# A change to a kernel

A Trainium2 kernel in raw Bass. Each change is traced through the code before it is run; then its result is given, and at the end why.

## The inputs

From the reference program:

~~~python
D_MODEL = 1024
BATCH = 1
SEQ = 256
DEPTH = 1
CHUNK = 64
SG_BLOCK = 128
A_WIDTH = 1024
A_GROUPS = 8
A_GROUP_DIM = A_WIDTH // A_GROUPS
B_WIDTH = 1024
B_GROUPS = 8
CONV_WIDTH = 3
D_FF = 4 * D_MODEL
N_BRANCHES = 2
EPS = 1e-6
IN_COLS = 2 * A_WIDTH + 3 * B_WIDTH + N_BRANCHES * D_MODEL
DEPTH_2 = 2
Q_BLOCK = 128
ROPE_THETA = 500000.0
NORM_EPS = 1e-6
N_MIXERS = 2
DA_HEADS = 8
DA_HEAD_DIM = D_MODEL // (2 * DA_HEADS)
DA_ROT = DA_HEAD_DIM // 4
MLA_HEADS = 16
MLA_Q_RANK = 384
MLA_KV_RANK = 256
MLA_NOPE = 64
MLA_ROPE = 32
MLA_V = 64
FFN_HIDDEN = 2816
N_DA_LAYERS = (DEPTH_2 + N_MIXERS - 1) // N_MIXERS
N_MLA_LAYERS = DEPTH_2 // N_MIXERS
_drawn_inputs = setup_inputs
def setup_inputs(seed=0):
    out = dict(first_inputs(seed))
    for name, value in second_inputs(seed + 1).items():
        if name != "x":
            out[name + "_2"] = value
    return out
def setup_inputs(seed=0):
    import zlib
    import numpy as np
    out = dict(_drawn_inputs(seed))
    spreads = {}
    factors = {'b_gate': 8.0,
     'attn_norm_g_2': 5.714,
     'ffn_norm_g_2': 7.228,
     'da_lam_q1_2': 8.0,
     'da_lam_k1_2': 3.233,
     'da_lam_q2_2': 2.768,
     'da_subln_g_2': 7.923,
     'mla_q_norm_g_2': 25.026,
     'mla_kv_norm_g_2': 30.852,
     'ffn_conv_b_2': 6.789,
     'final_norm_g_2': 32.211}
    for name, (base, spread) in spreads.items():
        noise = np.random.default_rng([zlib.crc32(name.encode()), seed]).standard_normal(out[name].shape)
        drawn = base * np.exp(spread * noise) if base else spread * noise
        out[name] = __import__('jax').numpy.asarray(drawn.astype(out[name].dtype))
    for name, factor in factors.items():
        out[name] = (out[name] * factor).astype(out[name].dtype)
    return out
~~~

## The kernel

This version passes the check below. Parts that the changes do not touch are left out, as marked.

~~~python
from contextlib import ExitStack
import concourse.bass as bass
from concourse import mybir
import numpy as np
ALU = mybir.AluOpType
ACT = mybir.ActivationFunctionType
AX = mybir.AxisListType
F32 = mybir.dt.float32
F32R = mybir.dt.float32r
P = 128
SEQ = 256
TT = SEQ // P
D = 1024
KT = D // P
EPS = 1e-6
CHUNK = 64
MASKED = -3.0e38
A_GROUPS = 8
D_FF = 4 * D
# ... lines 20 to 26 left out
HEAD = NOPE + ROPE
THETA = 500000.0
RING = 4
# ... lines 30 to 32 left out
PAIR = 2 * P
# ... lines 34 to 36 left out
COL = {}
# ... lines 38 to 44 left out
VEC_AT = [sum(VEC_TILES[:k]) for k in range(6)]
# ... lines 46 to 62 left out
def uses(n, bank=None):
    bank = bank_of(n) if bank is None else bank
    return sum(1 for m in PLAIN if m < n and bank_of(m) == bank)
# ... lines 66 to 69 left out
def down_chunk(j, units):
    return 2 * j + 3 if j < units - 2 else units + j
def chunk_words(n):
    n0 = gated_stage(n)
    if n0 is not None:
        return D if is_down(n - n0) else KT * PAIR
    if n == N_MLA + 2:
        return KT * (Q_RANK + KV_RANK + ROPE - 2 * PAIR)
# ... lines 78 to 81 left out
    return next((n0 for n0 in (N_FFN0, N_FFN1) if n0 <= n < n0 + 2 * FB), None)
def raw_slot(n):
    n0 = gated_stage(n)
    return n % RAW if n0 is None else n % RAW + RAW * ((n - n0) % 4 // 2)
def loads(n):
    n0 = gated_stage(n)
# ... lines 88 to 94 left out
def constants():
    ident = np.eye(P, dtype=np.float32)
    rots, tables = [], []
    for rot, starts in ((DA_ROT, (0, DA_DIM)), (ROPE, (NOPE,))):
        half = rot // 2
# ... lines 100 to 104 left out
        for s in starts:
            for d in range(half):
                one, two = s + d, s + half + d
# ... lines 108 to 113 left out
    return np.ascontiguousarray(np.concatenate([ident] + rots + tables, axis=1))
# ... lines 115 to 132 left out
def build(nc, a, out):
    ctx = ExitStack()
    with ctx:
        def sb(name, shape, dt=F32, scope=ctx):
            return scope.enter_context(nc.sbuf_tensor(name, shape, dt))
        def sem(name):
            return ctx.enter_context(nc.semaphore(name))
        raw = sb("raw", [P, RAW, SLOT])
        whl = sb("whl", [P, RING, 2, SLOT], F32R)
        xT = sb("xT", [P, KT, SEQ])
        hT = sb("hT", [P, KT, 2, SEQ], F32R)
        hf = sb("hf", [P, KT, SEQ])
        lat = sb("lat", [P, 5, 2, SEQ], F32R)
        zT = lat[:, 0:4, :, :].rearrange("p (a b) h s -> p a b h s", a=2)
        const = sb("const", [P, CONST_COLS])
        ident = const[:, 0:P]
        rot_da, rot_mla = const[:, P:2 * P], const[:, 2 * P:3 * P]
        cos_da, sin_da, cos_mla, sin_mla = [const[:, 3 * P + SEQ * k:3 * P + SEQ * (k + 1)] for k in range(4)]
        ones = {w: sb(f"ones_{w}", [P, P]) for w in (D, Q_RANK, KV_RANK)}
# ... lines 152 to 161 left out
        vstat = sb("vstat", [P, 3, TT])
# ... lines 163 to 165 left out
        mT = sb("mT", [P, KT, 2, SEQ], F32R, base_m)
        base_m.close()
        base_one = ExitStack()
        mixed = hf
        vtok = sb("vtok", [P, TT, D], F32, base_one)
        wsT = sb("wsT", [P, A_GROUPS, P], F32, base_one)
        bsb = sb("bsb", [P, A_GROUPS, P], F32, base_one)
        aT = sb("aT", [P, KT, 2, SEQ], F32R, base_one)
        cT = sb("cT", [P, KT, 2, SEQ], F32R, base_one)
        base_one.close()
        base_start = ExitStack()
        sb("pad", [P, TT * D + 2 * A_GROUPS * P], F32, base_start)
# ... lines 178 to 180 left out
        x_rows = sb("x_rows", [P, TT, D], F32, base_start)
# ... lines 182 to 185 left out
        v_sb = sb("v_sb", [P, TT, D], F32, base_two)
# ... lines 187 to 193 left out
        otok = hf[:].rearrange("p a b -> p (a b)").rearrange("p (t d) -> p t d", t=TT)
        opair = hf[:].rearrange("p a b -> p (a b)").rearrange("p (t c b e) -> p t c b e", t=TT, c=4, b=2)
        bank = [ctx.enter_context(nc.psum_tensor(f"bank{i}", [P, 2, SEQ], F32)) for i in range(RING)]
        up = [ctx.enter_context(nc.psum_tensor(f"up{i}", [P, 2, SEQ], F32)) for i in range(2)]
        px = ctx.enter_context(nc.psum_tensor("px", [P, 2, SEQ], F32))
        py = ctx.enter_context(nc.psum_tensor("py", [P, 2, SEQ], F32))
# ... lines 200 to 202 left out
        chunk_used = sem("chunk_used")
        bank_free = [sem(f"bank_free{b}") for b in range(RING)]
        x_landed, ws_landed, vec_landed, const_landed, bsb_landed, lam_landed = [
            sem(s) for s in ("x_landed", "ws_landed", "vec_landed", "const_landed", "bsb_landed", "lam_landed")]
        x_turned, x_read = sem("x_turned"), sem("x_read")
        vec_turned, vec_read = sem("vec_turned"), sem("vec_read")
        ws_turned, ws_read = sem("ws_turned"), sem("ws_read")
        const_set = sem("const_set")
        lam_sum, lam_exp = sem("lam_sum"), sem("lam_exp")
        dve_step, act_step = sem("dve_step"), sem("act_step")
        sq_ready = sem("sq_ready")
        x_ready = sem("x_ready")
        ss_ready, mean_ready, std_ready = sem("ss_ready"), sem("mean_ready"), sem("std_ready")
        hf_ready, h_hi, h_ready = sem("hf_ready"), sem("h_hi"), sem("h_ready")
        v_sq, v_std, v_norm = sem("v_sq"), sem("v_std"), sem("v_norm")
        mix_done, mix_read = sem("mix_done"), sem("mix_read")
        a_f, a_hi, a_ready = sem("a_f"), sem("a_hi"), sem("a_ready")
# ... lines 220 to 226 stand in the diff
            sem(s) for s in ("score_done", "neg_max", "prob_ready", "attn_ready")]
        turn_done, turn_read, pv_done, o_ready = [sem(s) for s in ("turn_done", "turn_read", "pv_done", "o_ready")]
        osq_ready, ostd_ready, of_ready, o_turned, o_hi, om_ready = [
            sem(s) for s in ("osq_ready", "ostd_ready", "of_ready", "o_turned", "o_hi", "om_ready")]
        lat_sq, lat_mean, lat_std, lat_f, lat_hi, lat_ready = [
            sem(s) for s in ("lat_sq", "lat_mean", "lat_std", "lat_f", "lat_hi", "lat_ready")]
        kpe_rot, kpe_ready, kpe_spread = sem("kpe_rot"), sem("kpe_ready"), sem("kpe_spread")
        kv_done, k_read, v_read, ov_read = sem("kv_done"), sem("k_read"), sem("v_read"), sem("ov_read")
        y_ready, y_turned, y_read, y_stored = sem("y_ready"), sem("y_turned"), sem("y_read"), sem("y_stored")
        DA_SCALE, MLA_SCALE = DA_DIM ** -0.5, HEAD ** -0.5
        IN_U, IN_V, IN_BG, IN_CG, IN_XS, IN_GA, IN_GB = [D * k for k in range(7)]
        rope_chunks = [N_DA + 3 * (r // 2) + r % 2 for r in range(8)] + [N_UQ + c for c in range(8)]
        block = ctx.enter_context(nc.Block())
        LATENTS = (3, 4, 0, 1, 2)
# ... lines 241 to 246 stand in the diff
        @block.sync
        def _(sp):
            def k_major(w):
                return w.rearrange("(t p) c -> p t c", p=P)
            w_in = k_major(a["w_in"][0])
            w_pa, w_pb, w_out = k_major(a["w_proj_a"][0]), k_major(a["w_proj_b"][0]), k_major(a["w_out"][0])
            w_ff1, w_ff2 = k_major(a["w_ff1"][0]), k_major(a["w_ff2"][0])
            w_qkv, w_o = k_major(a["da_w_qkv_2"][0]), k_major(a["da_w_o_2"][0])
            w_mla, w_uq, w_ukv, w_o2 = [k_major(a[k][0]) for k in ("mla_w_in_2", "mla_w_uq_2", "mla_w_ukv_2",
                                                                   "mla_w_o_2")]
            def load(n, src, i=0):
                _, kts, cols = src.shape
                dst = landing(n)[:, 0:kts * cols].rearrange("p (t c) -> p t c", c=cols)
                sp.lower_ap_dma(src)
                slot_free(n, i)
                sp.dma_start(dst, src).then_inc(landed[raw_slot(n)], 16)
            def slot_free(n, i=0):
# ... lines 264 to 306 left out
            def load_ffn(n0, units, load_up, load_down):
                for j in range(3):
                    load_up(n0 + j, j)
                with sp.Fori(0, units // 2 - 2) as i:
# ... lines 311 to 314 left out
                load_down(n0 + 2 * units - 5, units - 4)
                load_up(n0 + 2 * units - 4, units - 1)
                for j in range(units - 3, units):
                    load_down(n0 + down_chunk(j, units), j)
# ... lines 319 to 327 left out
            for j in range(4):
                for s in range(3):
                    load(N_DA + 3 * j + s, w_qkv[:, :, s * D + j * PAIR:s * D + (j + 1) * PAIR])
            load_square(N_WO, w_o)
            for l, n0 in ((0, N_FFN0), (1, N_FFN1)):
                if l == 1:
# ... lines 334 to 336 left out
                    for c in range(2):
                        load(N_UKV + c, w_ukv[:, :, c * D:(c + 1) * D])
# ... lines 339 to 345 left out
            for t in range(TT):
                sp.wait_ge(y_read, 2 * (t + 1))
                sp.dma_start(out[0, t * P:(t + 1) * P, :], v_sb[:, t, :]).then_inc(y_stored, 16)
            sp.wait_ge(y_stored, 16 * TT)
        @block.tensor
        def _(pe):
            mm = nc.tensor.matmul
            def weight(n, part, cols, kt, c0, m):
                return whl[:, n % RING, part, kt * cols + c0:kt * cols + c0 + m]
            def hi_lo(act, kt):
                return act[:, kt, 0, :], act[:, kt, 1, :]
            def columns(dst, n, cols, kt, c0, m, act, start, stop):
                hi, lo = act
                mm(dst, weight(n, 0, cols, kt, c0, m), hi, start=start, stop=False, skip_group_check=True)
                mm(dst, weight(n, 0, cols, kt, c0, m), lo, start=False, stop=False, skip_group_check=True)
                return mm(dst, weight(n, 1, cols, kt, c0, m), hi, start=False, stop=stop, skip_group_check=True)
            def tokens(dst, n, w_hi, w_lo, act, t, start, stop):
                hi, lo = act[0][:, t * P:(t + 1) * P], act[1][:, t * P:(t + 1) * P]
                mm(dst, hi, w_hi, start=start, stop=False, skip_group_check=True)
                mm(dst, hi, w_lo, start=False, stop=False, skip_group_check=True)
                return mm(dst, lo, w_hi, start=False, stop=stop, skip_group_check=True)
            def take(n, i=0):
# ... lines 368 to 370 left out
                return bank[bank_of(n)]
            def project(n, src, i=0, cols=PAIR, blocks=((0, P), (P, P)), kts=KT, first=None, half=None):
                b = take(n, i) if half in (None, 0) else bank[bank_of(n)]
                order = [(j, kt) for j in range(len(blocks)) for kt in range(kts) if half in (None, j)]
                if first is not None:
                    order.sort(key=lambda at: at[1])
                for j, kt in order:
# ... lines 378 to 380 left out
                    last = columns(b[0:m, j, :], n, cols, kt, c0, m, hi_lo(src, kt),
                                   j == 0 and kt == 0, kt == kts - 1)
                if half in (None, 1):
                    last.then_inc(chunk_used, 1)
            def project_tokens(n, src, first=None, half=None):
                b = take(n) if half in (None, 0) else bank[bank_of(n)]
                order = [(t, kt) for t in range(TT) for kt in range(KT) if half in (None, t)]
                if first is not None:
                    order.sort(key=lambda at: at[1])
                for t, kt in order:
                    if first is not None and t == 0:
                        first(kt)
                    last = tokens(b[:, t, :], n, weight(n, 0, PAIR, kt, 0, PAIR), weight(n, 1, PAIR, kt, 0, PAIR),
                                  hi_lo(src, kt), t, t == 0 and kt == 0, kt == KT - 1)
                if half in (None, 1):
                    last.then_inc(chunk_used, 1)
            def h_tile(k):
                return lambda kt: pe.wait_ge(h_ready, KT * k + kt + 1)
            def mean(k):
                pe.wait_ge(ss_ready, k + 1)
                mm(px[:, 0, :], ones[D][:], ss[:, 0, :], start=True, stop=False)
                mm(px[:, 0, :], ones[D][:], ss[:, 1, :], start=False, stop=False)
                pe.wait_ge(sq_ready, 4 * k + 4)
                mm(px[:, 0, :], ones[D][:], sq[2][:, 0, :], start=False, stop=False)
                mm(px[:, 0, :], ones[D][:], sq[2][:, 1, :], start=False, stop=True).then_inc(mean_ready, 1)
            pe.wait_ge(x_landed, 16)
            pe.wait_ge(const_landed, 16)
            for b in range(KT // 2):
                for k in range(2):
                    for t in range(TT):
                        last = nc.tensor.transpose(bank[b][:, k, t * P:(t + 1) * P],
                                                   x_rows[:, t, (2 * b + k) * P:(2 * b + k + 1) * P], ident)
                last.then_inc(x_turned, 1)
            pe.wait_ge(vec_landed, 16 * (len(VEC_ROWS) + 6))
            pyf = py[:].rearrange("p a b -> p (a b)")
            for v, rows in enumerate(VEC_TILES):
                last = nc.tensor.transpose(pyf[:, VEC_AT[v]:VEC_AT[v] + rows], vec_rows[0:rows, v, :],
                                           ident[0:rows, 0:rows])
            last.then_inc(vec_turned, 1)
# ... lines 420 to 422 left out
            for g in range(A_GROUPS):
                last = nc.tensor.transpose(up[g // 4][:, (g % 4) // 2, (g % 2) * P:(g % 2 + 1) * P],
                                           ws_rows[:, g, :], ident)
                if g % 4 == 3:
                    last.then_inc(ws_turned, 1)
# ... lines 428 to 436 left out
            def mix_tokens():
                pe.wait_ge(v_norm, TT)
                pe.wait_ge(ws_read, 4)
                for g in range(A_GROUPS):
                    if g >= 4 and g % 2 == 0:
                        pe.wait_ge(mix_read, g - 2)
                    for t in range(TT):
                        last = mm(up[g // 2 % 2][:, g % 2, t * P:(t + 1) * P], vtok[:, t, g * P:(g + 1) * P],
                                  wsT[:, g, :], start=True, stop=True)
                    if g % 2 == 1:
                        last.then_inc(mix_done, 1)
# ... lines 448 to 461 left out
            def ffn(l, n0, units, kts, k):
                f = ffs[l]
                def up_unit(j, m, q, i=0, first=None):
                    n = n0 + m
                    pe.wait_ge(lo_ready, i * RING + (n + 1))
                    if not (isinstance(j, int) and j < 2):
                        pe.wait_ge(f["up_read"], j - 1)
                    order = [(b, kt) for b in range(2) for kt in range(KT)]
                    if first is not None:
                        order.sort(key=lambda at: at[1])
                    for b, kt in order:
                        if first is not None and b == 0:
                            first(kt)
                        last = columns(up[q][:, b, :], n, PAIR, kt, b * P, P, hi_lo(hT, kt),
                                       b == 0 and kt == 0, kt == KT - 1)
                    last.then_inc(chunk_used, 1)
                def down_unit(j, m, q, i=0):
                    n = n0 + m
                    pe.wait_ge(lo_ready, i * RING + (n + 1))
# ... lines 481 to 494 stand in the diff
                down_unit(0, 3, 0)
                up_unit(3, 4, 1)
                down_unit(1, 5, 1)
                up_unit(4, 6, 0)
                with pe.Fori(1, units // 2 - 2) as i:
                    down_unit(i * 2, 3, 0, i)
                    up_unit(i * 2 + 3, 4, 1, i)
                    down_unit(i * 2 + 1, 5, 1, i)
                    up_unit(i * 2 + 4, 6, 0, i)
                down_unit(units - 4, 2 * units - 5, 0)
# ... lines 505 to 510 stand in the diff
            mean(2)
            mean(3)
            def rotate(r, rot, rows):
                n = rope_chunks[r]
                pe.wait_ge(bank_free[bank_of(n)], uses(n) + 1)
                if r > 0:
                    pe.wait_ge(rope_done, r)
                mm(bank[2][0:rows, :, :], rot[0:rows, 0:rows], t_dve[0:rows, r % 2, :, :],
                   start=True, stop=True).then_inc(rot_done, 1)
            pxf = px[:].rearrange("p a b -> p (a b)")
            def turn(weights, g):
                if g > 0:
                    pe.wait_ge(turn_read, g)
                for s in range(3):
                    last = nc.tensor.transpose(pxf[:, s * P:(s + 1) * P], weights[:, s * P:(s + 1) * P], ident)
                last.then_inc(turn_done, 1)
# ... lines 527 to 533 left out
            def scores(banks, q, k):
                for b, qc, kc in zip(banks, q, k):
                    dst = b[:].rearrange("p a b -> p (a b)")
                    mm(dst[:, 0:P], qc[:, 0:P], kc[:, 0:P], start=True, stop=True)
                    last = mm(dst[:, P:3 * P], qc[:, P:], kc, start=True, stop=True)
                last.then_inc(score_done, 1)
# ... lines 540 to 558 left out
            def da_outputs(c):
# ... lines 560 to 562 left out
                for b in range(2):
                    for t in range(TT):
                        last = nc.tensor.transpose(bank[3 - c % 2][:, b, t * P:(t + 1) * P], opair[:, t, c, b, :], ident)
                last.then_inc(o_turned, 1)
            for j in range(5):
                n, one, proj, att = N_DA + 3 * j, 2 * j - 2, j < 4, j >= 1
                if proj:
                    project(n, hT, first=h_tile(2) if j == 0 else None, half=None if j == 0 else 0)
# ... lines 571 to 576 left out
                if proj and j > 0:
                    project(n, hT, half=1)
                if proj:
                    project(n + 1, hT, half=0)
# ... lines 581 to 584 left out
                if proj:
                    project(n + 1, hT, half=1)
# ... lines 587 to 591 left out
                if proj:
                    project_tokens(n + 2, hT, half=0)
# ... lines 594 to 596 left out
                if proj:
                    project_tokens(n + 2, hT, half=1)
# ... lines 599 to 616 left out
            for dst, w, blocks in ((px[:, 0, :], Q_RANK, (0, 1, 2)), (px[:, 1, :], KV_RANK, (3, 4))):
                for blk in blocks:
                    last = mm(dst, ones[w][:], sq[blk // 2][:, blk % 2, :], start=blk == blocks[0],
                              stop=blk == blocks[-1])
            last.then_inc(lat_mean, 1)
            pe.wait_ge(bank_free[(N_MLA + 2) % RING], uses(N_MLA + 2) + 1)
            mm(py[0:HEAD, 0, :], rot_mla[0:HEAD, 0:HEAD], hf[0:HEAD, 5, :], start=True, stop=True).then_inc(kpe_rot, 1)
            pe.wait_ge(lat_ready, 2)
            for c in range(2):
                n = N_UKV + c
                pe.wait_ge(lo_ready, n + 1)
                for b in range(RING):
# ... lines 629 to 632 left out
                    for j in range(2):
                        for kt in range(2):
                            last = columns(bank[b][0:HEAD, j, :], n, D, kt, (2 * b + j) * P, HEAD,
                                           hi_lo(lat, 3 + kt), j == 0 and kt == 0, kt == 1)
                    last.then_inc(kv_done, 1)
                for t in range(TT):
# ... lines 639 to 642 left out
                    for kt in range(2):
                        w_hi, w_lo = [whl[:, n % RING, part, kt * D:(kt + 1) * D].rearrange(
                            "p (h s e) -> p h s e", s=2, e=MLA_V)[:, :, 1, :] for part in range(2)]
                        last = tokens(up[t][:], n, w_hi, w_lo, hi_lo(lat, 3 + kt), t, kt == 0, kt == 1)
                    if t == 0:
                        last.then_inc(kv_done, 1)
                    else:
                        last.then_inc(chunk_used, 1)
            def mla_scores(h):
# ... lines 652 to 654 left out
                scores([up[h % 2]], [q_sb[0:HEAD, h, :]], [k_sb[0:HEAD, h, :]])
# ... lines 656 to 662 left out
            def mla_outputs(blk):
                pe.wait_ge(ov_read, 2 * blk + 2)
                if blk > 0:
                    pe.wait_ge(om_ready, 4 + blk)
                for t in range(TT):
                    last = nc.tensor.transpose(bank[3][:, blk % 2, t * P:(t + 1) * P],
                                               otok[:, t, blk * P:(blk + 1) * P], ident)
                last.then_inc(o_turned, 1)
# ... lines 671 to 674 left out
            for c in range(12):
                n, s_one, w_one = N_UQ + c, 2 * (c - 2), 2 * (c - 3)
                proj, rot, sc, wt, ot = [lag <= c < 8 + lag for lag in range(5)]
                q_args = dict(cols=2 * HEAD, blocks=((0, HEAD), (HEAD, HEAD)), kts=Q_RANK // P)
                if proj:
                    project(n, lat, half=0, **q_args)
# ... lines 681 to 686 left out
                if proj:
                    project(n, lat, half=1, **q_args)
# ... lines 689 to 702 left out
            for t in range(TT):
                for half in range(2):
                    for k in range(4):
                        if t == 0:
                            pe.wait_ge(y_ready, 4 * half + k + 1)
                        last = nc.tensor.transpose(bank[2 * t + half][:, k // 2, k % 2 * P:(k % 2 + 1) * P],
                                                   hf[:, 4 * half + k, t * P:(t + 1) * P], ident)
                    last.then_inc(y_turned, 1)
        @block.scalar
        def _(act):
            step = Steps(act, act_step)
            fn = nc.scalar.activation
            def split_hi(n, i=0):
# ... lines 716 to 723 left out
                fn(whl[:, slot, 0, 0:w], landing(n)[:, 0:w], ACT.Copy).then_inc(hi_ready, 1)
            def squares(k, pair_ready):
                fn(eps[:, 1:2], eps[:, 0:1], ACT.Sqrt)
                for c in range(4):
                    pair_ready(c)
                    fn(ss[:] if c == 0 else sq[c - 1], xT[:, 2 * c:2 * c + 2, :],
                       ACT.Square).then_inc(sq_ready, 1)
            def deviation(k):
                act.wait_ge(mean_ready, k + 1)
                fn(std[:, 0, :], px[:, 0, :], ACT.Sqrt, bias=eps[:, 0:1]).then_inc(std_ready, 1)
            def round_h(k):
                for kt in range(KT):
                    act.wait_ge(hf_ready, KT * k + kt + 1)
                    fn(hT[:, kt, 0, :], hf[:, kt, :], ACT.Copy).then_inc(h_hi, 1)
# ... lines 738 to 746 left out
            fn(lam[:, 2:4], lam[:, 0:2], ACT.Exp).then_inc(lam_exp, 1)
            for c in range(4):
# ... lines 749 to 751 left out
                fn(vtok[:, :, c * PAIR:(c + 1) * PAIR], bank[c][:], ACT.Gelu).then_inc(bank_free[c], 1)
# ... lines 753 to 755 left out
            for t in range(TT):
                if t > 0:
                    act.wait_ge(v_sq, t)
                fn(t_flat, vtok[:, t, :], ACT.Square, accum_out=vstat[:, 0, t:t + 1]).then_inc(v_sq, 1)
            act.wait_ge(v_sq, TT)
            fn(vstat[:, 1, :], vstat[:, 0, :], ACT.Sqrt, bias=eps[:, 0:1], scale=1.0 / D).then_inc(v_std, 1)
            def mixer(i):
# ... lines 763 to 767 left out
                fn(t_act[:, 1, :, :], bank[0][:], ACT.Copy).then_inc(bank_free[0], 1)
# ... lines 769 to 771 left out
                fn(cT[:, bass.ds(i * 2, 2), 0, :], t_dve[:, 1, :, :], ACT.Copy).then_inc(c_hi, 1)
# ... lines 773 to 776 left out
                fn(t_act[:, 0, :, :], bank[3][:], ACT.Gelu).then_inc(bank_free[3], 1)
                act.wait_ge(a_f, i + 1)
                fn(aT[:, bass.ds(i * 2, 2), 0, :], t_dve[:, 0, :, :], ACT.Copy).then_inc(a_hi, 1)
# ... lines 780 to 782 left out
            with act.Fori(0, 4) as i:
                for s in range(4):
                    n = N_GATE + s
                    split_hi(n + LEAD, i)
                    if s % 2 == 0:
                        free_wait(n, i)
                        for b in range(2):
                            ins = fn(t_act[:, s // 2, b, :], bank[s][:, b, :], ACT.Sigmoid,
                                     bias=vcol[:, bass.ds(i * 2 + (COL["b_gate"] + KT * (s // 2) + b), 1)])
                        ins.then_inc(bank_free[s], 1)
                act.wait_ge(m_f, i + 1)
                fn(mT[:, bass.ds(i * 2, 2), 0, :], t_dve[:, 0, :, :], ACT.Copy).then_inc(m_hi, 1)
            def square_stage(n0, k):
                for c in range(4):
                    n = n0 + c
                    split_hi(n + LEAD)
                    if c == 0:
                        fn(eps[:, 1:2], eps[:, 0:1], ACT.Sqrt)
                    act.wait_ge(bank_free[n % RING], uses(n) + 1)
                    fn(ss[:] if c == 0 else sq[c - 1], xT[:, 2 * c:2 * c + 2, :],
                       ACT.Square).then_inc(sq_ready, 1)
                deviation(k)
            def ffn(l, n0, units, k):
                f = ffs[l]
                conv = lambda tap, b, j: vcol[:, bass.ds(j + (conv_col(l - 1, tap) + FB * b), 1)]
                def unit(j, m, i=0, ahead=None):
# ... lines 809 to 814 left out
                    if l == 0:
                        fn(t_act[:, q, :, :], up[q][:], ACT.Relu).then_inc(f["up_read"], 1)
                        split(0)
                        split(1)
                    else:
                        fn(conv_in[:, q, :, 2:], up[q][:], ACT.Copy)
                        for b in range(2):
                            ins = fn(conv_out[:, q, b, :], up[q][:, b, :], ACT.Identity, bias=conv(3, b, j),
# ... lines 823 to 826 left out
                        fn(t_act[:, q, 0, :], conv_out[:, q, 0, :], ACT.Silu).then_inc(f["silu"], 1)
# ... lines 828 to 830 left out
                        act.wait_ge(chunk_used, i * RING + (n0 + m + 2))
                    if l == 0:
                        fn(zT[:, q, :, 0, :], t_dve[:, q, :, :], ACT.Copy).then_inc(f["z_hi"], 1)
                    else:
                        fn(zT[:, q, 0, 0, :], t_dve[:, q, 0, :], ACT.Copy).then_inc(f["z_hi"], 1)
                split_hi(n0 + 2)
                unit(0, 0, ahead=(3,))
                unit(1, 1, ahead=(4,))
                unit(2, 2)
                passes = units // 2 - 2
                whole = passes if l == 0 else passes - 1
                with act.Fori(0, whole) as i:
                    unit(i * 2 + 3, 4, i)
                    unit(i * 2 + 4, 6, i)
                if whole < passes:
                    unit(whole * 2 + 3, 4, whole)
                    unit(whole * 2 + 4, 6, whole)
# ... lines 848 to 853 stand in the diff
            round_h(1)
            ffn(0, N_FF, FF_UNITS, 2)
            squares(3, lambda c: act.wait_ge(x_ready, 2 * c + 2))
            deviation(3)
            round_h(2)
            pxf = px[:].rearrange("p a b -> p (a b)")
            def exponentials(h, g, banks):
                act.wait_ge(neg_max, g + 1)
                if h >= 2:
                    if g < DA_HEADS:
                        act.wait_ge(attn_ready, g - 1)
                    else:
                        act.wait_ge(turn_done, g - 1)
                for c, b in enumerate(banks):
                    flat = b[:].rearrange("p a b -> p (a b)")
                    for t, cols in enumerate((slice(0, P), slice(P, 3 * P))):
                        k = 2 * c + t
                        ins = fn(prob[:, h % 2, c, cols], flat[:, cols], ACT.Exp, bias=stat[:, h % 4, k:k + 1],
                                 accum_out=stat[:, h % 4, 4 + k:5 + k])
                ins.then_inc(prob_ready, 1)
            def take_turned(g):
# ... lines 875 to 877 left out
                fn(attnT[:], pxf[:, 0:3 * P], ACT.Copy).then_inc(turn_read, 1)
            def output_squares(c):
                act.wait_ge(o_ready, c + 1)
                for t in range(TT):
                    for b in range(2):
                        k = 4 * c + 2 * t + b
                        ins = fn(t_act[:, t, b, 0:P], opair[:, t, c, b, :], ACT.Square,
                                 accum_out=ostat[:, 0, k:k + 1])
                ins.then_inc(osq_ready, 1)
            def output_deviation(c):
                act.wait_ge(osq_ready, c + 2)
                fn(ostat[:, 1, 4 * c:4 * c + 8], ostat[:, 0, 4 * c:4 * c + 8], ACT.Sqrt, bias=eps[:, 0:1],
                   scale=1.0 / (2 * DA_DIM)).then_inc(ostd_ready, 1)
            def round_outputs(c):
                act.wait_ge(o_turned, c + 1)
                fn(mT[:, 2 * c:2 * c + 2, 0, :], bank[3 - c % 2][:], ACT.Identity,
                   scale=subln[:, 0:1]).then_inc(o_hi, 1)
            for j in range(5):
                n, one, proj, att = N_DA + 3 * j, 2 * j - 2, j < 4, j >= 1
                if att:
                    free_wait(n - 1)
                    fn(v_sb[:, :, (j - 1) * PAIR:j * PAIR], bank[bank_of(n - 1)][:],
                       ACT.Copy).then_inc(bank_free[bank_of(n - 1)], 1)
# ... lines 901 to 932 left out
            for s in range(3):
# ... lines 934 to 936 left out
                if s < 2:
                    fn(sq[s], hf[:, 2 * s:2 * s + 2, :], ACT.Square).then_inc(lat_sq, 1)
                else:
                    fn(sq[2][:, 0, :], hf[:, 4, :], ACT.Square).then_inc(lat_sq, 1)
            act.wait_ge(lat_mean, 1)
            fn(std[:], px[:], ACT.Sqrt, bias=eps[:, 0:1]).then_inc(lat_std, 1)
            for at, k in enumerate(LATENTS):
                act.wait_ge(lat_f, at + 1)
                fn(lat[:, k, 0, :], hf[:, k, :], ACT.Copy).then_inc(lat_hi, 1)
            for c in range(2):
                split_hi(N_UKV + c + LEAD)
                for t in range(TT):
# ... lines 949 to 952 left out
                    fn(v_sb[:, t, c * 512:(c + 1) * 512].rearrange("p (a b) -> p a b", a=2), up[t][:],
                       ACT.Copy).then_inc(v_read, 1)
            for c in range(12):
# ... lines 956 to 959 left out
                for b in range(2):
                    if wt:
                        take_turned(DA_HEADS + w_one + b)
                    if sc:
                        exponentials(s_one + b, DA_HEADS + s_one + b, [up[b]])
                if ot:
                    act.wait_ge(o_turned, 4 + c - 4 + 1)
                    fn(mT[:, c - 4, 0, :], bank[3][:, c % 2, :], ACT.Copy).then_inc(o_hi, 1)
# ... lines 968 to 970 left out
            for g in range(4):
                t, half = g // 2, g % 2
                act.wait_ge(y_turned, g + 1)
                fn(v_sb[:, t, half * 512:(half + 1) * 512], bank[g][:].rearrange("p a b -> p (a b)"), ACT.Copy).then_inc(y_read, 1)
        @block.gpsimd
        def _(pool):
            pool.wait_ge(kpe_ready, 1)
            rows = slice(NOPE, HEAD)
            for h in range(MLA_HEADS):
                ins = nc.gpsimd.tensor_copy(k_sb[rows, h, :], hf[rows, 6, :])
            ins.then_inc(kpe_spread, 1)
        @block.vector
        def _(dve):
            step = Steps(dve, dve_step)
            tt, ts, stt, copy = (nc.vector.tensor_tensor, nc.vector.tensor_scalar, nc.vector.scalar_tensor_tensor,
                                 nc.vector.tensor_copy)
            def split_lo(n, i=0):
# ... lines 988 to 993 left out
                tt(whl[:, slot, 1, 0:w], landing(n)[:, 0:w], whl[:, slot, 0, 0:w].bitcast(F32),
                   ALU.subtract).then_inc(lo_ready, 1)
            def chunk_wait(n, i=0):
                dve.wait_ge(chunk_used, i * RING + (n + 1))
            def add_squares(k, c):
                dve.wait_ge(sq_ready, 4 * k + c + 1)
                ins = tt(ss[:], ss[:], sq[c - 1], ALU.add)
# ... lines 1001 to 1013 left out
            def normalise(name, k0, k):
                def lo(kt):
                    dve.wait_ge(h_hi, KT * k + kt + 1)
                    tt(hT[:, kt, 1, :], hf[:, kt, :], hT[:, kt, 0, :].bitcast(F32), ALU.subtract).then_inc(h_ready, 1)
                for kt in range(KT):
                    stt(hf[:, kt, :], xT[:, kt, :], gain(name, k0 + kt), rstd[:, 0, :], ALU.mult,
# ... lines 1020 to 1022 left out
                lo(KT - 1)
            nc.vector.memset(eps[:], EPS)
            for w in (D, Q_RANK, KV_RANK):
# ... lines 1026 to 1028 left out
            for b in range(KT // 2):
                dve.wait_ge(x_turned, b + 1)
                copy(xT[:, 2 * b:2 * b + 2, :], bank[b][:]).then_inc(x_read, 1)
            dve.wait_ge(vec_turned, 1)
            vec = step.mark(copy(vcol[:], py[:].rearrange("p a b -> p (a b)")[:, 0:VEC_COLS]))
# ... lines 1034 to 1040 left out
            for u in range(2):
                dve.wait_ge(ws_turned, u + 1)
                turned = up[u][:].rearrange("p a (b c) -> p (a b) c", c=P)
                copy(wsT[0:CHUNK, 4 * u:4 * u + 4, :], turned[0:CHUNK]).then_inc(ws_read, 1)
                copy(wsT[CHUNK:P, 4 * u:4 * u + 4, CHUNK:P], turned[CHUNK:P, :, CHUNK:P]).then_inc(ws_read, 1)
            dve.wait_ge(lam_landed, 64)
            for j in range(2):
                step.wait(step.mark(tt(lam_rows[:, 2 * j, :], lam_rows[:, 2 * j, :], lam_rows[:, 2 * j + 1, :], ALU.mult)))
                ins = nc.vector.tensor_reduce(lam[:, j:j + 1], lam_rows[:, 2 * j, :], AX.X, ALU.add)
# ... lines 1050 to 1055 left out
            step.wait(step.mark(tt(lam[:, 4:5], lam[:, 3:4], lam[:, 2:3], ALU.subtract)))
            ts(lam[:, 5:6], lam[:, 4:5], -LAMBDA_INIT, None, ALU.add)
            dve.wait_ge(v_std, 1)
            step.wait(step.mark(nc.vector.reciprocal(vstat[:, 2, :], vstat[:, 1, :])))
            for t in range(TT):
                ts(vtok[:, t, :], vtok[:, t, :], vstat[:, 2, t:t + 1], None, ALU.mult).then_inc(v_norm, 1)
            def mix_scale():
                dve.wait_ge(bsb_landed, 16)
                for g in range(A_GROUPS):
                    if g % 2 == 0:
                        dve.wait_ge(mix_done, g // 2 + 1)
                    rows = bsb[:, g:g + 1, :].broadcast_to([P, TT, P])
                    stt(mixed[:, g, :].rearrange("p (t i) -> p t i", t=TT),
                        up[g // 2 % 2][:, g % 2, :].rearrange("p (t i) -> p t i", t=TT),
                        gain("norm_v_g", g), rows, ALU.mult, ALU.add).then_inc(mix_read, 1)
            def convolve(q, b, col, bias=None):
                src, dst = conv_in[:, q, b, :], conv_out[:, q, b, :]
                if bias is None:
                    first = ts(dst, src[:, 2:], col(2), None, ALU.mult)
                else:
                    first = ts(dst, src[:, 2:], col(2), bias, ALU.mult, ALU.add)
                step.wait(step.mark(first))
                step.wait(step.mark(stt(dst, src[:, 1:SEQ + 1], col(1), dst, ALU.mult, ALU.add)))
                return stt(dst, src[:, 0:SEQ], col(0), dst, ALU.mult, ALU.add)
            def mixer(i, spatial=False):
# ... lines 1081 to 1083 left out
                chunk_wait(n + 1, i)
                dve.wait_ge(bank_free[0], i + (uses(n) + 1))
                own = i + (uses(n + 1) + 1)
                tt(conv_in[:, 0, :, 2:], bank[1][:], t_act[:, 1, :, :], ALU.mult).then_inc(bank_free[1], 1)
                dve.wait_ge(bank_free[1], own)
                for b in range(2):
                    col = lambda tap: vcol[:, bass.ds(i * 2 + (COL["conv_w"] + KT * tap + b), 1)]
                    step.wait(step.mark(convolve(0, b, col)))
                split_lo(n + 2 + LEAD, i)
                chunk_wait(n + 2, i)
                tt(t_dve[:, 1, :, :], conv_out[:, 0, :, :], bank[2][:], ALU.mult).then_inc(bank_free[2], 1)
# ... lines 1095 to 1099 left out
                tt(cT[:, bass.ds(i * 2, 2), 1, :], t_dve[:, 1, :, :], cT[:, bass.ds(i * 2, 2), 0, :].bitcast(F32),
# ... lines 1101 to 1104 left out
                tt(t_dve[:, 0, :, :], t_act[:, 0, :, :], mixed[:, bass.ds(i * 2, 2), :], ALU.mult).then_inc(a_f, 1)
                dve.wait_ge(a_hi, i + 1)
                tt(aT[:, bass.ds(i * 2, 2), 1, :], t_dve[:, 0, :, :], aT[:, bass.ds(i * 2, 2), 0, :].bitcast(F32),
# ... lines 1108 to 1113 left out
            with dve.Fori(0, 4) as i:
                n = N_GATE
                for s in range(4):
                    split_lo(n + s + LEAD, i)
                    if s % 2 == 1:
                        chunk_wait(n + s, i)
                        dve.wait_ge(bank_free[s - 1], i + (uses(n + s - 1) + 1))
                        tt(conv_out[:, s // 2, :, :], bank[s][:], t_act[:, s // 2, :, :],
                           ALU.mult).then_inc(bank_free[s], 1)
                        dve.wait_ge(bank_free[s], i + (uses(n + s) + 1))
                tt(t_dve[:, 0, :, :], conv_out[:, 0, :, :], conv_out[:, 1, :, :], ALU.add).then_inc(m_f, 1)
                dve.wait_ge(m_hi, i + 1)
                tt(mT[:, bass.ds(i * 2, 2), 1, :], t_dve[:, 0, :, :], mT[:, bass.ds(i * 2, 2), 0, :].bitcast(F32),
                   ALU.subtract).then_inc(m_ready, 1)
            def square_stage(n0, k):
                for c in range(4):
                    n = n0 + c
                    split_lo(n + LEAD)
                    chunk_wait(n)
                    tt(xT[:, 2 * c:2 * c + 2, :], xT[:, 2 * c:2 * c + 2, :], bank[n % RING][:],
                       ALU.add).then_inc(bank_free[n % RING], 1)
                sum_squares(k)
                reciprocal_deviation(k)
            def ffn(l, n0, units, k):
                f = ffs[l]
                def unit(j, m, i=0, ahead=None):
# ... lines 1140 to 1145 left out
                    if l == 0:
                        tt(t_dve[:, q, :, :], t_act[:, q, :, :], t_act[:, q, :, :], ALU.mult).then_inc(f["z_f"], 1)
                        split(0)
                        split(1)
                        z_lo, z_f, z_hi = zT[:, q, :, 1, :], t_dve[:, q, :, :], zT[:, q, :, 0, :]
                    else:
                        def tap(t, b):
                            dst = conv_out[:, q, b, :]
                            return stt(dst, conv_in[:, q, b, t:SEQ + t],
                                       vcol[:, bass.ds(j + (conv_col(l - 1, t) + FB * b), 1)], dst, ALU.mult, ALU.add)
# ... lines 1156 to 1163 left out
                        tt(t_dve[:, q, 0, :], t_act[:, q, 0, :], conv_out[:, q, 1, :], ALU.mult).then_inc(f["z_f"], 1)
                        split(1)
                        z_lo, z_f, z_hi = zT[:, q, 0, 1, :], t_dve[:, q, 0, :], zT[:, q, 0, 0, :]
                    dve.wait_ge(f["z_hi"], j + 1)
                    tt(z_lo, z_f, z_hi.bitcast(F32), ALU.subtract).then_inc(f["z_ready"], 1)
                split_lo(n0 + 2)
                unit(0, 0, ahead=(3,))
                unit(1, 1, ahead=(4,))
                unit(2, 2)
                passes = units // 2 - 2
                whole = passes if l == 0 else passes - 1
                with dve.Fori(0, whole) as i:
                    step.enter(i, 0 if l == 0 else 6)
                    unit(i * 2 + 3, 4, i)
                    unit(i * 2 + 4, 6, i)
                step.leave(whole)
                if whole < passes:
                    unit(whole * 2 + 3, 4, whole)
                    unit(whole * 2 + 4, 6, whole)
# ... lines 1183 to 1195 stand in the diff
            normalise("norm_ff_g", 0, 1)
            ffn(0, N_FF, FF_UNITS, 2)
            for kt in range(KT):
                stt(xT[:, kt, :], xT[:, kt, :], gain("norm_final_g", kt), rstd[:, 0, :], ALU.mult,
                    ALU.mult).then_inc(x_ready, 1)
            sum_squares(3)
            reciprocal_deviation(3)
            normalise("attn_norm_g_2", 0, 2)
            def rope_start(r, rows, scale):
                n = rope_chunks[r]
                chunk_wait(n)
                ts(t_dve[0:rows, r % 2, :, :], bank[bank_of(n)][0:rows], scale, None,
                   ALU.mult).then_inc(bank_free[bank_of(n)], 1)
            def rope_finish(r, rows, cos, sin, dst):
                q, n = r % 2, rope_chunks[r]
                dve.wait_ge(bank_free[bank_of(n)], uses(n) + 1)
                if r > 0:
                    dve.wait_ge(rope_done, r)
                one = step.mark(tt(conv_out[0:rows, 0, :, :], t_dve[0:rows, q, :, :],
                                   cos[0:rows].unsqueeze(1).broadcast_to([rows, 2, SEQ]), ALU.mult))
                dve.wait_ge(rot_done, r + 1)
                two = step.mark(tt(conv_out[0:rows, 1, :, :], bank[2][0:rows],
                                   sin[0:rows].unsqueeze(1).broadcast_to([rows, 2, SEQ]), ALU.mult))
                step.wait(two)
                tt(dst, conv_out[0:rows, 0, :, :], conv_out[0:rows, 1, :, :], ALU.add).then_inc(rope_done, 1)
            def row_max(h, g, banks):
                dve.wait_ge(score_done, g + 1)
                for b in banks:
                    last = step.mark(nc.vector.memset(b[0:CHUNK, :, CHUNK:P], MASKED))
                step.wait(last)
                for c, b in enumerate(banks):
                    flat = b[:].rearrange("p a b -> p (a b)")
                    for t, cols in enumerate((slice(0, P), slice(P, 3 * P))):
                        k = 2 * c + t
                        ins = nc.vector.tensor_reduce(stat[:, h % 4, k:k + 1], flat[:, cols], AX.X, ALU.max,
                                                      negate=True)
                ins.then_inc(neg_max, 1)
            def weights(h):
# ... lines 1234 to 1244 left out
                for t, cols in enumerate(tiles):
                    ins = stt(attn[:, h % 2, cols], prob[:, h % 2, 1, cols], stat[:, q, 12 + t:13 + t],
                              attn[:, h % 2, cols], ALU.mult, ALU.add)
                ins.then_inc(attn_ready, 1)
            def take_outputs(c):
                dve.wait_ge(pv_done, 2 * c + 2)
                copy(opair[:, :, c], py[:].rearrange("p b (t e) -> p t b e", t=TT)).then_inc(o_ready, 1)
            def norm_outputs(c):
# ... lines 1253 to 1256 left out
                factor = ostat[:, 2, k].rearrange("p (t b) -> p t b", t=TT).unsqueeze(3).broadcast_to([P, TT, 2, P])
                tt(opair[:, :, c], opair[:, :, c], factor, ALU.mult).then_inc(of_ready, 1)
            def split_outputs(c):
                dve.wait_ge(o_hi, c + 1)
                stt(mT[:, 2 * c:2 * c + 2, 1, :], bank[3 - c % 2][:], subln[:, 0:1],
                    mT[:, 2 * c:2 * c + 2, 0, :].bitcast(F32), ALU.mult, ALU.subtract).then_inc(om_ready, 1)
            for j in range(5):
                n, one, proj, att = N_DA + 3 * j, 2 * j - 2, j < 4, j >= 1
                pair = slice(2 * j, 2 * j + 2)
# ... lines 1266 to 1276 left out
                if proj:
                    split_lo(n + 1 + LEAD)
                    rope_finish(2 * j, P, cos_da, sin_da, q_sb[:, pair, :])
# ... lines 1280 to 1301 left out
            normalise("attn_norm_g_2", KT, 4)
            for s in range(3):
                n = N_MLA + s
                split_lo(n + LEAD)
                chunk_wait(n)
                if s < 2:
                    copy(hf[:, 2 * s:2 * s + 2, :], bank[n % RING][:]).then_inc(bank_free[n % RING], 1)
                else:
                    step.mark(copy(hf[:, 4, :], bank[n % RING][:, 0, :]))
                    copy(hf[0:HEAD, 5, :], bank[n % RING][0:HEAD, 1, :]).then_inc(bank_free[n % RING], 1)
            dve.wait_ge(bank_free[(N_MLA + 2) % RING], uses(N_MLA + 2) + 1)
            rows = slice(NOPE, HEAD)
            step.mark(tt(hf[rows, 6, :], hf[rows, 5, :], cos_mla[rows], ALU.mult))
            dve.wait_ge(kpe_rot, 1)
            step.wait(step.mark(tt(hf[rows, 7, :], py[rows, 0, :], sin_mla[rows], ALU.mult)))
            tt(hf[rows, 6, :], hf[rows, 6, :], hf[rows, 7, :], ALU.add).then_inc(kpe_ready, 1)
            dve.wait_ge(lat_std, 1)
            step.wait(step.mark(nc.vector.reciprocal(rstd[:], std[:])))
            for k in LATENTS:
                name, row, half = ("mla_q_norm_g_2", k, 0) if k < 3 else ("mla_kv_norm_g_2", k - 3, 1)
                stt(hf[:, k, :], hf[:, k, :], gain(name, row), rstd[:, half, :], ALU.mult, ALU.mult).then_inc(lat_f, 1)
            for at, k in enumerate(LATENTS):
                dve.wait_ge(lat_hi, at + 1)
                tt(lat[:, k, 1, :], hf[:, k, :], lat[:, k, 0, :].bitcast(F32), ALU.subtract).then_inc(lat_ready, 1)
            for c in range(2):
                split_lo(N_UKV + c + LEAD)
                for b in range(RING):
                    dve.wait_ge(kv_done, 5 * c + b + 1)
                    h = 8 * c + 2 * b
                    copy(k_sb[0:NOPE, h:h + 2, :], bank[b][0:NOPE]).then_inc(k_read, 1)
            def mla_head(h):
# ... lines 1333 to 1335 left out
                for t in range(TT):
# ... lines 1337 to 1339 left out
            for c in range(12):
# ... lines 1341 to 1346 left out
                if sc:
                    row_max(s_one, DA_HEADS + s_one, [up[0]])
# ... lines 1349 to 1352 left out
                if sc:
                    row_max(s_one + 1, DA_HEADS + s_one + 1, [up[1]])
                if wt:
                    mla_head(w_one + 1)
                if ot:
                    dve.wait_ge(o_hi, 4 + c - 4 + 1)
                    tt(mT[:, c - 4, 1, :], bank[3][:, c % 2, :], mT[:, c - 4, 0, :].bitcast(F32),
                       ALU.subtract).then_inc(om_ready, 1)
            square_stage(N_WO2, 6)
            normalise("ffn_norm_g_2", KT, 5)
            ffn(2, N_FFN1, FB, 7)
            for kt in range(KT):
                stt(hf[:, kt, :], xT[:, kt, :], gain("final_norm_g_2", kt), rstd[:, 0, :], ALU.mult,
                    ALU.mult).then_inc(y_ready, 1)
def kernel(**inputs):
# ... lines 1368 to 1374 left out
    out = nc.dram_tensor("out", (1, SEQ, D), F32, kind="ExternalOutput").ap()
# ... lines 1376 to 1378 left out
~~~

## The check

Each version is built for the chip and then run in the instruction-level simulator with its race detector on. The run must end, and the outputs must be finite and agree with the reference within bounds. A version can fail by a data race, a semaphore race, a deadlock, NaN or inf, wrong values, a read of memory that it has not written, or a refusal by the build. The simulator fills memory that was never written with NaN and refuses most reads of bytes that still belong to an earlier tile.

## Change 1, to the kernel above

~~~diff
--- before.py
+++ after.py
@@ -220,7 +220,7 @@
         c_hi, c_ready = sem("c_hi"), sem("c_ready")
         m_f, m_hi, m_ready = sem("m_f"), sem("m_hi"), sem("m_ready")
         ffs = [{k: sem(f"{k}{l}") for k in ("up_read", "conv_g", "silu", "z_f", "z_hi", "z_ready", "sum_done",
-                                     "x_done")}
+                                     "sum_copied", "sum_turned", "x_done")}
                for l in range(3)]
         rot_done, rope_done = sem("rot_done"), sem("rope_done")
         score_done, neg_max, prob_ready, attn_ready = [
@@ -241,6 +241,9 @@
         K0 = DA_HEADS
         def score_banks(h):
             return bank[0:2] if h == DA_HEADS - 1 else up
+        def flat(b):
+            return b[:].rearrange("p a b -> p (a b)")
+        sums = hf[:].rearrange("p (g a) b -> p g (a b)", g=4)
         def landing(n):
             s = raw_slot(n)
             return raw[:, s, :] if s < RAW else raw_more[:, s - RAW, :]
@@ -481,14 +484,28 @@
                     pe.wait_ge(f["z_ready"], j + 1)
                     begin = isinstance(j, int) and j == 0
                     end = isinstance(j, int) and j == units - 1
-                    for blk in range(KT):
-                        for kt in range(kts):
-                            last = columns(bank[blk // 2][:, blk % 2, :], n, D, kt, blk * P, P,
-                                           (zT[:, q, kt, 0, :], zT[:, q, kt, 1, :]),
-                                           begin and kt == 0 and blk % 2 == 0, end and kt == kts - 1)
-                        if end and blk % 2 == 1 and blk < KT - 1:
-                            last.then_inc(f["sum_done"], 1)
+                    for half in range(2):
+                        for t in range(TT):
+                            for kt in range(kts):
+                                w_hi, w_lo = [weight(n, part, D, kt, half * 512, 512) for part in range(2)]
+                                last = tokens(flat(bank[2 * half + t]), n, w_hi, w_lo,
+                                              (zT[:, q, kt, 0, :], zT[:, q, kt, 1, :]), t,
+                                              begin and kt == 0, end and kt == kts - 1)
+                            if end and 2 * half + t < 3:
+                                last.then_inc(f["sum_done"], 1)
                     last.then_inc(chunk_used, 1)
+                def turn_sums():
+                    for half in range(2):
+                        pe.wait_ge(f["sum_copied"], 2 * half + 2)
+                        for pair in range(2):
+                            if half == 1:
+                                pe.wait_ge(f["x_done"], pair + 1)
+                            for k in range(2):
+                                for t in range(TT):
+                                    col = (2 * pair + k) * P
+                                    last = nc.tensor.transpose(up[pair][:, k, t * P:(t + 1) * P],
+                                                               sums[:, 2 * half + t, col:col + P], ident)
+                            last.then_inc(f["sum_turned"], 1)
                 up_unit(0, 0, 0, first=h_tile(k))
                 up_unit(1, 1, 1)
                 up_unit(2, 2, 0)
@@ -505,6 +522,7 @@
                 up_unit(units - 1, 2 * units - 4, 1)
                 for j in range(units - 3, units):
                     down_unit(j, down_chunk(j, units), j % 2)
+                turn_sums()
             project_square(N_OUT, mT, m_pair)
             mean(1)
             ffn(0, N_FF, FF_UNITS, 2, 1)
@@ -848,6 +866,9 @@
                 m = 2 * units - 4
                 unit(units - 1, m)
                 split_hi(n0 + m + 5)
+                for half in range(2):
+                    act.wait_ge(f["sum_done"], 2 * half + 1)
+                    fn(sums[:, 2 * half, :], flat(bank[2 * half]), ACT.Copy).then_inc(f["sum_copied"], 1)
                 squares(k, lambda c: act.wait_ge(f["x_done"], c + 1))
                 deviation(k)
             square_stage(N_OUT, 1)
@@ -1183,13 +1204,17 @@
                 m = 2 * units - 4
                 unit(units - 1, m)
                 split_lo(n0 + m + 5)
+                dve.wait_ge(f["sum_done"], 2)
+                copy(sums[:, 1, :], flat(bank[1])).then_inc(f["sum_copied"], 1)
                 for c in range(4):
-                    if c < 3:
-                        dve.wait_ge(f["sum_done"], c + 1)
-                    else:
+                    if c == 2:
+                        chunk_wait(n0 + 2 * units - 1)
+                        copy(sums[:, 3, :], flat(bank[3])).then_inc(f["sum_copied"], 1)
+                    if c == 3:
                         add_squares(k, 1)
-                        chunk_wait(n0 + 2 * units - 1)
-                    tt(xT[:, 2 * c:2 * c + 2, :], xT[:, 2 * c:2 * c + 2, :], bank[c][:], ALU.add).then_inc(f["x_done"], 1)
+                    dve.wait_ge(f["sum_turned"], c + 1)
+                    tt(xT[:, 2 * c:2 * c + 2, :], xT[:, 2 * c:2 * c + 2, :], up[c % 2][:],
+                       ALU.add).then_inc(f["x_done"], 1)
                 add_squares(k, 2)
                 reciprocal_deviation(k)
             square_stage(N_OUT, 1)
~~~

### Trace

1. The diff, hunk by hunk.
 - Semaphores: each of the three `ffs` dictionaries gains `sum_copied` and `sum_turned`, six more semaphores.
 - Names: `flat(b)` views a PSUM bank as [P, 512]. `sums` views `hf` ([P, 8, 256]) as [P, 4, 512], so group g covers `hf` rows 2g and 2g+1.
 - PE `down_unit`: swaps operand roles. zT is now stationary and 512 weight columns move, with token-major results in `bank[2 * half + t]`. `sum_done` increments change position.
 - PE `turn_sums`: 16 transposes from `sums` into `up[0]` and `up[1]`, with waits on `sum_copied` and `x_done`. It is called after the last `down_unit`.
 - ACT: copies `bank[0]` and `bank[2]` into `sums`, incrementing `sum_copied`.
 - DVE: copies `bank[1]` and `bank[3]` into `sums`, incrementing `sum_copied`. The residual add now reads `up[c % 2]`.

2. `down_unit` arithmetic. `weight(n, part, D, kt, half * 512, 512)` is columns kt*1024 + half*512 for 512, inside kts*1024. `tokens` takes `hi[:, t*128:(t+1)*128]` of a 256-token row as the stationary operand, [128, 128], and forms hi·w_hi + hi·w_lo + lo·w_hi, the same three products as before. The output is 512 fp32, exactly one 2 KiB bank, the limit the Trainium skill's PSUM page gives. Both operands are F32R as before. Legal.

3. Accumulation flags. For unit 0 each of the four banks gets `start` at kt == 0 only, on its first matmul. That matmul covers all 512 columns and 128 partitions, so no second group shares the bank. Later units start with False and accumulate over set bits. Each bank's last matmul has stop at unit units-1. Sound.

4. `sum_done` counts. On the last unit, `2 * half + t` runs 0, 1, 2, 3, and increments happen for 0, 1, 2: value 1 after bank 0, 2 after bank 1, 3 after bank 2. Bank 3 is signalled by `chunk_used`. ACT waits 1 for bank 0 and 3 for bank 2. DVE waits 2 for bank 1 and `chunk_wait(n0 + 2 * units - 1)` for bank 3. The last down chunk is `down_chunk(units-1)` = 2*units - 1, so that wait is for the right chunk. All four bank reads follow completed writes, and PE is in another bank meanwhile.

5. Is `hf` free when ACT and DVE write `sums`? Its last readers are `round_h` on ACT and `lo` on DVE. `lo` increments `h_ready`, which PE awaits before the first up matmuls; `z_ready` and the final `sum_done` follow from those. So every old read precedes the copies. Closed by `first=h_tile(k)`.

6. Are the `up` banks free when `turn_sums` starts? The last up unit's PSUM data are read before that unit's z is formed, and the last `down_unit` waits `pe.wait_ge(f["z_ready"], j + 1)` with j = units-1. For half 1, `pe.wait_ge(f["x_done"], pair + 1)` follows the DVE add that read `up[pair]` at c = pair. Closed.

7. Indexing of the transposes. half h, pair p, k, t: the source is `sums[:, 2h+t, (2p+k)*128 ...]`, tokens t and columns h*512 + (2p+k)*128. That is feature block 4h+2p+k, landing in `up[p][:, k, t*128...]`. DVE c = 2h + p adds to `xT[:, 2c:2c+2]`, blocks 4h+2p and +1. Matches. `sums` and `ident` are both F32.

8. `sum_copied`: who meets which wait? The wait is
 `pe.wait_ge(f["sum_copied"], 2 * half + 2)`,
 so half 0 wants 2, intended to mean banks 0 and 1 copied. The increments:
 - ACT bank 0, after `sum_done` ≥ 1.
 - ACT bank 2, after `sum_done` ≥ 3.
 - DVE bank 1, after `sum_done` ≥ 2.
 - DVE bank 3, in the c == 2 branch, after `sum_turned` ≥ 2 for c = 1.
 
 Does anything stop ACT's second increment arriving before DVE's first? ACT's loop is `for half in range(2)` with only `act.wait_ge(f["sum_done"], 2 * half + 1)`. That value comes from PE alone. PE does not wait for DVE's bank 1 copy between the bank 1 and bank 2 matmuls of `down_unit`. So ACT can finish both copies, taking the count to 2, while DVE is still in or before `copy(sums[:, 1, :], flat(bank[1]))`.

9. Consequence of step 8. With 1 + 1 from ACT, PE passes the half 0 wait and its t = 1 transposes read `sums[:, 1, col:col + P]`, not yet ordered after DVE's write. The architecture page of the Trainium skill states that engines run in parallel and synchronise only through semaphores, so no other order exists. In likely timing DVE is early: bank 1's copy can start while PE still computes banks 2 and 3. The values may well be right in the run, but the wait at 2 is met by {ACT0, DVE1} or {ACT0, ACT2}. That ambiguity exists on every schedule.

10. Does an existing semaphore show the same pattern safely ordered? `bank_free` is incremented by ACT and DVE, but in the printed mixer DVE first waits for ACT's count on `bank_free[0]`. Here no ACT wait mentions DVE's bank 1 copy and no DVE wait mentions ACT's copies. The half 1 wait for 4 needs all four increments, so it is unambiguous; only the half 0 wait is faulty.

11. Deadlock check. DVE c = 0, 1 need `sum_turned` 1, 2, which need only `sum_copied` 2. c == 2 copies bank 3, giving 4. PE half 1 then waits `x_done` 1 and 2, already given. c == 3 runs `add_squares(k, 1)`, which waits `sq_ready` 4k+2; ACT gives it after `x_done` 2. The cycle is free.

12. After the FFN, `hf` is rewritten by DVE only after `sum_turned` reached 4, which follows all PE reads. The ACT copies precede those under half 1's full count. A local `flat` in `exponentials` and `row_max` shadows the new function only inside those functions. Fine.

13. Forecast. Arithmetic, indexing, bank reuse and progress hold. The first fault met is the half 0 wait on `sum_copied`, which two unordered engines' increments can satisfy in different combinations. The unordered read of `sums[:, 1]` follows from that same wait and comes after it. A semaphore race is the expected report, with a data race on `hf` the alternative form.

Verdict before the run: it fails with a semaphore race (chance of passing: 5 in 100).

### Result

The version failed with a semaphore race.

~~~text
SemaphoreRace: PE (I-2237) waits for semaphore $156 sum_copied0 >= 2, which can be met by Activation (I-5734) (incremented it to 1), DVE (I-7104) (incremented it to 2) and also by Activation (I-5734) (incremented it to 1), Activation (I-5736) (incremented it to 3): on hardware the wait may pass after either.
~~~

## Trying a fix

Step 8 found this fault: PE's wait for `sum_copied0` >= 2 can be met by Activation I-5734 with DVE I-7104, or by I-5734 with Activation I-5736. ACT's bank 2 copy therefore has to follow DVE's bank 1 copy.

~~~diff
--- before.py
+++ after.py
@@ -869,4 +869,6 @@
                 for half in range(2):
                     act.wait_ge(f["sum_done"], 2 * half + 1)
+                    if half == 1:
+                        act.wait_ge(f["sum_copied"], 2)
                     fn(sums[:, 2 * half, :], flat(bank[2 * half]), ACT.Copy).then_inc(f["sum_copied"], 1)
                 squares(k, lambda c: act.wait_ge(f["x_done"], c + 1))
~~~

Before ACT's second increment only its bank 0 copy and DVE's bank 1 copy can count, so 2 means both. DVE's bank 3 copy already follows `sum_turned` >= 2. The wait for 4 takes all four increments. DVE's bank 1 copy needs only `sum_done` >= 2 from PE, so the new wait closes no cycle. The remaining risk is a second fault, in left-out lines or numerical bounds, that the race hid. Chance of passing: 90 in 100.

The patched version passed the check.

The run confirms the repair in the simulator; the patched version was not run on a chip. It cures the fault with more order than the data need: ACT's `bank[2]` copy no longer overlaps DVE's `bank[1]` copy. The forecast's "only its bank 0 copy and DVE's bank 1 copy can count" is false: DVE's bank 3 copy may also count before ACT's second, but only after PE passed its wait for 2. It is thus ordered after both increments that the waits for 2 count, and 2 still means both.

## Why change 1 failed

The message shows two different sets of increments that meet PE's wait for 2. An increment that a wait does not count is safe when it is ordered after the wait, or after the increments that the wait counts; ACT's second increment was ordered after neither, because nothing put it after DVE's bank 1 copy. Before the change DVE read each bank itself, behind PE's own `sum_done` and `chunk_used`, so there were no copies and no shared count of them. The Trainium skill's architecture page says that engines synchronise only through semaphores, so a chip may be harmed too: stale `hf` would enter the residual. That outcome was not run.

The trace in hindsight. The forecast was right. Step 8 decided it, by listing all four increments and finding that the two from ACT meet the half 0 wait; step 9 drew the stale read from it. The deadlock doubt of step 11 and the arithmetic and index doubts of steps 2 to 4 and 7 are settled for the simulator by the patched version, which keeps those lines and adds one wait on ACT. The second form named, a data race on `hf`, has the same cause and was not reported for the patched version.

To carry over. When two or more engines increment one semaphore and a wait wants an intermediate count, list every increment that can arrive by then. One that is ordered after the wait, or after the increments that the wait is meant to count, does no harm; if one engine's later increment can stand in for another's, the wait proves nothing about the other.
